# Start-up reordering of the fused SSD / SGU / PEER kernel: dt tables interleaved with the first SSD tiles, loads split over two DMA queues, and projections carried across stage boundaries

A Trainium2 kernel in raw Bass, reviewed for correctness before it was run.

## The reference

~~~python
import math
import jax, jax.numpy as jnp
from jax import lax
import numpy as np
D_MODEL = 2048
BATCH = 1
SEQ = 512
DEPTH = 1
DEC_BATCH = 8
DEC_SEQ = 1
PAST_LEN = 4096
PAGE_SIZE = 128
SSD_EXPAND = 2
D_INNER = SSD_EXPAND * D_MODEL
SSD_HEADDIM = 64
SSD_HEADS = D_INNER // SSD_HEADDIM
SSD_GROUPS = 8
SSD_STATE = 128
SSD_CONV = 4
SSD_CHUNK = 128
CONV_DIM = D_INNER + 2 * SSD_GROUPS * SSD_STATE
MLP_CHUNK = 128
D_GATE = D_MODEL
MLP_GROUPS = 16
MLP_GROUP_DIM = D_GATE // MLP_GROUPS
PEER_HEADS = 8
PEER_KEYS = 128
PEER_EXPERTS = PEER_KEYS * PEER_KEYS
PEER_DKEY = 256
PEER_TOPK = 16
PEER_BLOCK = 128
DN_ALPHA = (2.0 * DEPTH) ** 0.25
DN_BETA = (8.0 * DEPTH) ** -0.25
LN_EPS = 1e-5
RMS_EPS = 1e-5
D_IN_PROJ = D_INNER + CONV_DIM + SSD_HEADS + 2 * D_GATE + 2 * D_MODEL
IN_SPLITS = (D_INNER, D_INNER + CONV_DIM, D_INNER + CONV_DIM + SSD_HEADS,
             D_INNER + CONV_DIM + SSD_HEADS + 2 * D_GATE)
kernel_name = "hybrid_ssd_chunkmlp_peer_step"
def layer_norm(x, g, b):
    xf = x.astype(jnp.float32)
    mu = jnp.mean(xf, axis=-1, keepdims=True)
    xc = xf - mu
    var = jnp.mean(xc * xc, axis=-1, keepdims=True)
    return (xc * lax.rsqrt(var + LN_EPS) * g + b).astype(x.dtype)
def causal_conv(xbc, conv_state, conv_w, conv_b):
    L = xbc.shape[1]
    xp = jnp.concatenate([conv_state.astype(xbc.dtype), xbc], axis=1)
    out = conv_b + sum(xp[:, k:k + L] * conv_w[k] for k in range(SSD_CONV))
    return out, xp[:, L:]
def ssd_scan(xh, dt, A, Bm, Cm, init_state):
    b, L = xh.shape[:2]
    G, R, P, N = SSD_GROUPS, SSD_HEADS // SSD_GROUPS, SSD_HEADDIM, SSD_STATE
    Q = min(SSD_CHUNK, L)
    Lp = -(-L // Q) * Q
    nc = Lp // Q
    pad = Lp - L
    f32 = jnp.float32
    xh = jnp.pad(xh.astype(f32), ((0, 0), (0, pad), (0, 0), (0, 0)))
    dt = jnp.pad(dt.astype(f32), ((0, 0), (0, pad), (0, 0)))
    Bm = jnp.pad(Bm.astype(f32), ((0, 0), (0, pad), (0, 0), (0, 0)))
    Cm = jnp.pad(Cm.astype(f32), ((0, 0), (0, pad), (0, 0), (0, 0)))
    x_c = xh.reshape(b, nc, Q, G, R, P)
    dt_c = dt.reshape(b, nc, Q, G, R)
    B_c = Bm.reshape(b, nc, Q, G, N)
    C_c = Cm.reshape(b, nc, Q, G, N)
    acum = jnp.cumsum(dt_c * A.reshape(G, R), axis=2)
    xdt = x_c * dt_c[..., None]
    seg = acum[:, :, :, None] - acum[:, :, None, :]
    causal = jnp.tril(jnp.ones((Q, Q), dtype=bool))[None, None, :, :, None, None]
    decay = jnp.exp(jnp.where(causal, seg, -jnp.inf))
    cb = jnp.einsum('bcign,bcjgn->bcijg', C_c, B_c)
    y_diag = jnp.einsum('bcijg,bcijgr,bcjgrp->bcigrp', cb, decay, xdt)
    decay_to_end = jnp.exp(acum[:, :, -1:] - acum)
    chunk_states = jnp.einsum('bcjgn,bcjgr,bcjgrp->bcgrpn', B_c, decay_to_end, xdt)
    chunk_decay = jnp.exp(acum[:, :, -1])
    def step(carry, inp):
        st, dcy = inp
        return carry * dcy[..., None, None] + st, carry
    init = init_state.astype(f32).reshape(b, G, R, P, N)
    final, states_in = lax.scan(step, init, (jnp.moveaxis(chunk_states, 1, 0),
                                             jnp.moveaxis(chunk_decay, 1, 0)))
    states_in = jnp.moveaxis(states_in, 0, 1)
    y_off = jnp.einsum('bcign,bcgrpn,bcigr->bcigrp', C_c, states_in, jnp.exp(acum))
    y = (y_diag + y_off).reshape(b, Lp, SSD_HEADS, P)[:, :L]
    return y, final.reshape(b, SSD_HEADS, P, N).astype(init_state.dtype)
def ssd_branch(z, xbc, dt_raw, conv_state, ssm_state, conv_w, conv_b, dt_bias, a_log, d_skip, norm_w):
    b, L = z.shape[:2]
    xbc_c, new_conv = causal_conv(xbc, conv_state, conv_w, conv_b)
    xbc_c = jax.nn.silu(xbc_c)
    xs, Bm, Cm = jnp.split(xbc_c, (D_INNER, D_INNER + SSD_GROUPS * SSD_STATE), axis=-1)
    dt = jax.nn.softplus(dt_raw.astype(jnp.float32) + dt_bias.astype(jnp.float32))
    A = -jnp.exp(a_log.astype(jnp.float32))
    xh = xs.reshape(b, L, SSD_HEADS, SSD_HEADDIM)
    y, new_ssm = ssd_scan(xh, dt, A, Bm.reshape(b, L, SSD_GROUPS, SSD_STATE),
                          Cm.reshape(b, L, SSD_GROUPS, SSD_STATE), ssm_state)
    y = y + d_skip.astype(jnp.float32)[:, None] * xh.astype(jnp.float32)
    yg = (y.reshape(b, L, D_INNER) * jax.nn.silu(z.astype(jnp.float32)))
    yg = yg.reshape(b, L, SSD_GROUPS, D_INNER // SSD_GROUPS)
    yg = yg * lax.rsqrt(jnp.mean(yg * yg, axis=-1, keepdims=True) + RMS_EPS)
    y_out = (yg.reshape(b, L, D_INNER) * norm_w).astype(z.dtype)
    return y_out, new_conv, new_ssm
def chunk_sgu_branch(uv, ln_g, ln_b, w_s, b_s):
    b, L = uv.shape[:2]
    uv = jax.nn.gelu(uv, approximate=False)
    u, v = jnp.split(uv, 2, axis=-1)
    v = layer_norm(v, ln_g, ln_b)
    Lp = -(-L // MLP_CHUNK) * MLP_CHUNK
    nc = Lp // MLP_CHUNK
    vc = jnp.pad(v, ((0, 0), (0, Lp - L), (0, 0))).reshape(b, nc, MLP_CHUNK, MLP_GROUPS, MLP_GROUP_DIM)
    w = w_s * jnp.tril(jnp.ones((MLP_CHUNK, MLP_CHUNK), dtype=w_s.dtype))
    s = jnp.einsum('gij,bcjgd->bcigd', w, vc) + b_s.T[None, None, :, :, None]
    s = s.reshape(b, Lp, D_GATE)[:, :L]
    n_last = L - MLP_CHUNK * ((L - 1) // MLP_CHUNK)
    return u * s, v[:, L - n_last:]
def peer(h, w_q, sub_keys, u_tab, v_tab):
    b, L, D = h.shape
    T = b * L
    t = h.reshape(T, D)
    K = PEER_TOPK
    q = (t @ w_q).astype(jnp.float32).reshape(T, PEER_HEADS, 2, PEER_DKEY // 2)
    s = jnp.einsum('thsd,hskd->thsk', q, sub_keys.astype(jnp.float32))
    top_s, top_i = lax.top_k(s, K)
    cand = (top_s[:, :, 0, :, None] + top_s[:, :, 1, None, :]).reshape(T, PEER_HEADS, K * K)
    best_s, best_c = lax.top_k(cand, K)
    i1 = jnp.take_along_axis(top_i[:, :, 0], best_c // K, axis=-1)
    i2 = jnp.take_along_axis(top_i[:, :, 1], best_c % K, axis=-1)
    expert = i1 * PEER_KEYS + i2
    gate = jax.nn.softmax(best_s, axis=-1).astype(h.dtype)
    nb = -(-T // PEER_BLOCK)
    Tp = nb * PEER_BLOCK
    pad = Tp - T
    t_b = jnp.pad(t, ((0, pad), (0, 0))).reshape(nb, PEER_BLOCK, D)
    e_b = jnp.pad(expert, ((0, pad), (0, 0), (0, 0))).reshape(nb, PEER_BLOCK, PEER_HEADS, K)
    g_b = jnp.pad(gate, ((0, pad), (0, 0), (0, 0))).reshape(nb, PEER_BLOCK, PEER_HEADS, K)
    def block(args):
        tb, eb, gb = args
        ue = u_tab[eb]
        ve = v_tab[eb]
        act = jax.nn.gelu(jnp.einsum('td,thkd->thk', tb, ue), approximate=False)
        return jnp.einsum('thk,thkd->td', gb * act, ve)
    out = lax.map(block, (t_b, e_b, g_b))
    return out.reshape(Tp, D)[:T].reshape(b, L, D)
def trunk(x, conv_states, ssm_states, w_in, conv_w, conv_b, dt_bias, a_log, d_skip, ssd_norm_w,
          sgu_ln_g, sgu_ln_b, sgu_w, sgu_b, w_branch_a, w_branch_b, w_out, ln1_g, ln1_b,
          peer_wq, peer_keys, peer_u, peer_v, ln2_g, ln2_b):
    new_conv, new_ssm, new_v = [], [], []
    for i in range(DEPTH):
        proj = x @ w_in[i]
        z, xbc, dt_raw, uv, gates = jnp.split(proj, IN_SPLITS, axis=-1)
        y_a, c_i, s_i = ssd_branch(z, xbc, dt_raw, conv_states[i], ssm_states[i], conv_w[i], conv_b[i],
                                   dt_bias[i], a_log[i], d_skip[i], ssd_norm_w[i])
        y_b, v_i = chunk_sgu_branch(uv, sgu_ln_g[i], sgu_ln_b[i], sgu_w[i], sgu_b[i])
        g_a, g_b = jnp.split(jax.nn.sigmoid(gates), 2, axis=-1)
        merged = g_a * (y_a @ w_branch_a[i]) + g_b * (y_b @ w_branch_b[i])
        mix = merged @ w_out[i]
        h = layer_norm(DN_ALPHA * x + mix, ln1_g[i], ln1_b[i])
        x = layer_norm(DN_ALPHA * h + peer(h, peer_wq[i], peer_keys[i], peer_u[i], peer_v[i]),
                       ln2_g[i], ln2_b[i])
        new_conv.append(c_i)
        new_ssm.append(s_i)
        new_v.append(v_i)
    return x, jnp.stack(new_conv), jnp.stack(new_ssm), jnp.stack(new_v)
def setup_inputs(seed: int = 0) -> dict:
    key = jax.random.key(seed)
    ks = jax.random.split(key, 32)
    nrm = lambda k, shape, s: jax.random.normal(k, shape, jnp.float32) * s
    dt0 = jnp.exp(jax.random.uniform(ks[5], (DEPTH, SSD_HEADS), jnp.float32,
                                     minval=math.log(1e-3), maxval=math.log(1e-1)))
    return {
        "x_prompt": nrm(ks[0], (BATCH, SEQ, D_MODEL), 1.0),
        "x_sample": nrm(ks[1], (DEC_BATCH, DEC_SEQ, D_MODEL), 1.0),
        "state_conv": nrm(ks[2], (DEPTH, DEC_BATCH, SSD_CONV - 1, CONV_DIM), 1.0),
        "state_ssm": nrm(ks[3], (DEPTH, DEC_BATCH, SSD_HEADS, SSD_HEADDIM, SSD_STATE), 0.5),
        "w_in": nrm(ks[4], (DEPTH, D_MODEL, D_IN_PROJ), D_MODEL ** -0.5),
        "conv_w": nrm(ks[6], (DEPTH, SSD_CONV, CONV_DIM), SSD_CONV ** -0.5),
        "conv_b": nrm(ks[7], (DEPTH, CONV_DIM), 0.01),
        "dt_bias": dt0 + jnp.log(-jnp.expm1(-dt0)),
        "a_log": jnp.log(jax.random.uniform(ks[8], (DEPTH, SSD_HEADS), jnp.float32, minval=1.0, maxval=16.0)),
        "d_skip": 1.0 + nrm(ks[9], (DEPTH, SSD_HEADS), 0.1),
        "ssd_norm_w": 1.0 + nrm(ks[10], (DEPTH, D_INNER), 0.01),
        "sgu_ln_g": 1.0 + nrm(ks[11], (DEPTH, D_GATE), 0.01),
        "sgu_ln_b": nrm(ks[12], (DEPTH, D_GATE), 0.01),
        "sgu_w": nrm(ks[13], (DEPTH, MLP_GROUPS, MLP_CHUNK, MLP_CHUNK), MLP_CHUNK ** -0.5),
        "sgu_b": 1.0 + nrm(ks[14], (DEPTH, MLP_GROUPS, MLP_CHUNK), 0.01),
        "w_branch_a": nrm(ks[15], (DEPTH, D_INNER, D_MODEL), D_INNER ** -0.5),
        "w_branch_b": nrm(ks[16], (DEPTH, D_GATE, D_MODEL), D_GATE ** -0.5),
        "w_out": nrm(ks[17], (DEPTH, D_MODEL, D_MODEL), DN_BETA * D_MODEL ** -0.5),
        "ln1_g": 1.0 + nrm(ks[18], (DEPTH, D_MODEL), 0.01),
        "ln1_b": nrm(ks[19], (DEPTH, D_MODEL), 0.01),
        "peer_wq": nrm(ks[20], (DEPTH, D_MODEL, PEER_HEADS * PEER_DKEY), D_MODEL ** -0.5),
        "peer_keys": nrm(ks[21], (DEPTH, PEER_HEADS, 2, PEER_KEYS, PEER_DKEY // 2), (PEER_DKEY // 2) ** -0.5),
        "peer_u": nrm(ks[22], (DEPTH, PEER_EXPERTS, D_MODEL), D_MODEL ** -0.5),
        "peer_v": nrm(ks[23], (DEPTH, PEER_EXPERTS, D_MODEL), DN_BETA),
        "ln2_g": 1.0 + nrm(ks[24], (DEPTH, D_MODEL), 0.01),
        "ln2_b": nrm(ks[25], (DEPTH, D_MODEL), 0.01),
    }
def reference(x_prompt, x_sample, state_conv, state_ssm, w_in, conv_w, conv_b, dt_bias, a_log, d_skip,
              ssd_norm_w, sgu_ln_g, sgu_ln_b, sgu_w, sgu_b, w_branch_a, w_branch_b, w_out, ln1_g, ln1_b,
              peer_wq, peer_keys, peer_u, peer_v, ln2_g, ln2_b):
    b_p = x_prompt.shape[0]
    conv0 = jnp.zeros((DEPTH, b_p, SSD_CONV - 1, CONV_DIM), x_prompt.dtype)
    ssm0 = jnp.zeros((DEPTH, b_p, SSD_HEADS, SSD_HEADDIM, SSD_STATE), state_ssm.dtype)
    y_prompt, conv_prompt, ssm_prompt, sgu_v_prompt = trunk(
        x_prompt, conv0, ssm0, w_in, conv_w, conv_b, dt_bias, a_log, d_skip, ssd_norm_w,
        sgu_ln_g, sgu_ln_b, sgu_w, sgu_b, w_branch_a, w_branch_b, w_out, ln1_g, ln1_b,
        peer_wq, peer_keys, peer_u, peer_v, ln2_g, ln2_b)
    y_sample, conv_sample, ssm_sample, sgu_v_sample = trunk(
        x_sample, state_conv, state_ssm, w_in, conv_w, conv_b, dt_bias, a_log, d_skip, ssd_norm_w,
        sgu_ln_g, sgu_ln_b, sgu_w, sgu_b, w_branch_a, w_branch_b, w_out, ln1_g, ln1_b,
        peer_wq, peer_keys, peer_u, peer_v, ln2_g, ln2_b)
    return (y_prompt, y_sample, conv_prompt, ssm_prompt, sgu_v_prompt, conv_sample, ssm_sample, sgu_v_sample)
_drawn_inputs = setup_inputs
def setup_inputs(seed=0):
    import zlib
    import numpy as np
    out = dict(_drawn_inputs(seed))
    spreads = {}
    factors = {'conv_b': 3.528,
     'ssd_norm_w': 16.986,
     'sgu_ln_g': 52.691,
     'sgu_ln_b': 20.497,
     'sgu_b': 15.404,
     'ln2_g': 177.221,
     'ln2_b': 171.273}
    for name, (base, spread) in spreads.items():
        noise = np.random.default_rng([zlib.crc32(name.encode()), seed]).standard_normal(out[name].shape)
        drawn = base * np.exp(spread * noise) if base else spread * noise
        out[name] = __import__('jax').numpy.asarray(drawn.astype(out[name].dtype))
    for name, factor in factors.items():
        out[name] = (out[name] * factor).astype(out[name].dtype)
    return out
~~~

## The kernel before

This version passed the check below.

Parts that the change does not touch are left out, as marked.

~~~python
from contextlib import ExitStack
import numpy as np
import concourse.bass as bass
from concourse import mybir
F32 = mybir.dt.float32
U32 = mybir.dt.uint32
ALU = mybir.AluOpType
ACT = mybir.ActivationFunctionType
AX_X = mybir.AxisListType.X
P = 128
D = 2048
KB = D // P
TP = 512
NS = 8
T = TP + NS
H2 = T // 2
CH = 4
G = 8
HG = 8
HD = 64
NH = G * HG
GT = HG * HD // P
NST = 128
CT = 2 + GT
FT = D // P
EPS = 1e-5
ALPHA = 2.0 ** 0.25
PH = 8
TOPK = 16
NEG = -3.0e38
WCOLS = KB * P
N_SSD = G * (CT + GT)
O_V = N_SSD
O_U = O_V + FT
O_GATE = O_U + FT
O_BR = O_GATE + 2 * FT
O_OUT = O_BR + 3 * FT
O_Q = O_OUT + FT
N_TILES = O_Q + FT
ORDER = list(range(O_GATE))
# ... lines 41 to 46 left out
P_GB, P_GA, P_WB, P_WA = O_GATE, O_GATE + FT, O_GATE + 2 * FT, O_GATE + 3 * FT
P_OUT, P_Q = O_OUT, O_Q
N_GROUPS = N_TILES - FT
PASS_CHUNKS = ((0, 2), (2, 2))
PASSES = len(PASS_CHUNKS)
RINGS = (3, 3)
RING = max(RINGS)
BLOCK_PASS = [i for i, (first, count) in enumerate(PASS_CHUNKS) for _ in range(count)]
GP_B = CT * 4
GP_NW = GP_B + CT
GP_D = GP_NW + GT
GP_N = GP_D + GT
SLOTS = 2 * P
LAG = 6
STEPS_B = (13, 20, 16, 32, 15, 32, 16, 3, 18)
EARLY = 2
SHARED = 4
YB, MA = 3 * HG * P, 4 * HG * P
# ... lines 65 to 171 left out
class Samples:
    BUFS = 3
# ... lines 174 to 184 left out
    def begin(self, k, name, first=0):
# ... lines 186 to 188 left out
        self.bc_in, self.ready, self.summed = (k.sem(f"{name}_smp_{m}") for m in ("bc_in", "ready", "summed"))
    def load(self, pool, v):
        r = v - self.first
        if r >= self.BUFS:
# ... lines 193 to 235 left out
class Experts:
    def __init__(self, k, small, big, lag):
# ... lines 238 to 249 left out
        sem = lambda n: k.nc.alloc_semaphore(name=f"ex_{n}")
# ... lines 251 to 385 left out
class Kernel:
    def __init__(self, nc, a, o):
        self.nc, self.a, self.o = nc, a, o
    def sem(self, name):
        handle = self.nc.alloc_semaphore(name=f"{name}_{self.phase}")
# ... lines 391 to 402 left out
    def region(self, part):
# ... lines 404 to 412 left out
        return cut
    def load_weight(self, sp, p):
        while self.loaded < PASSES * N_TILES and self.loaded - RINGS[self.loaded // N_TILES] <= p:
            q = self.loaded
# ... lines 417 to 442 left out
    def plan(self):
# ... lines 444 to 462 left out
        return at
    def steps(self, ps, *key):
        return self.at.get((ps.i,) + key, ())
    def span(self, ps, *names):
        return [s for key, r in self.at.items() if key[0] == ps.i and key[1] in names for s in r]
    def build(self):
# ... lines 469 to 471 left out
        self.w_in = [[nc.alloc_semaphore(name=f"w_in{j}{half}") for half in "ab"] for j in range(RING)]
        self.half_used = nc.alloc_semaphore(name="w_half_used")
        self.free = [nc.alloc_semaphore(name=f"bank_free{j}") for j in range(2)]
        self.w_used = nc.alloc_semaphore(name="w_used")
        self.head_done, self.gate_done = nc.alloc_semaphore(name="head_done"), nc.alloc_semaphore(name="gate_done")
        self.state_dram = nc.dram_tensor("state_carry", [G, P, HG * HD], F32).ap()
        self.acum_dram = nc.dram_tensor("acum_rows_dram", [CH * NH, P], F32).ap()
        self.bc_dram = nc.dram_tensor("smp_bc_dram", [G, 2, NS, P], F32).ap()
        self.h_dram = nc.dram_tensor("h_sample", [NS, D], F32).ap()
        self.ys = [nc.dram_tensor(f"acts_by_token{i}", [P, G * GT, count * P + (NS if i == 0 else 0)], F32).ap()
                   for i, (first, count) in enumerate(PASS_CHUNKS)]
        self.x_rows = nc.dram_tensor("x_rows", [P, KB * P * PASS_CHUNKS[-1][1]], F32).ap()
# ... lines 484 to 492 left out
        self.x_next, self.v_out = nc.alloc_semaphore(name="x_next"), nc.alloc_semaphore(name="v_out")
        self.last_out = nc.alloc_semaphore(name="last_out")
        with self.root:
            sb = lambda name, shape, dt=F32: self.root.enter_context(nc.sbuf_tensor(name, shape, dt))
# ... lines 497 to 503 left out
            self.psum = self.root.enter_context(nc.psum_tensor("psum", [P, 8, 512], F32))
# ... lines 505 to 516 left out
            with ExitStack() as gemm:
                gs = lambda name, shape: gemm.enter_context(nc.sbuf_tensor(name, shape, F32))
# ... lines 519 to 529 left out
    def first_pass(self, ps, rows_a):
        with ExitStack() as st:
            sb = lambda name, shape: st.enter_context(self.nc.sbuf_tensor(name, shape, F32))
            cut, every = self.region(flat(rows_a)), KB * ps.n
            xs, yb, m_acts = cut(KB, ps.n), cut(max(YB, every)), self.late[:, 0:max(MA, every)]
            spare = self.shared[:, 0:max(MA, every)]
            late = flat(rows_a)[:, KB * ps.n:KB * (ps.n + TP - ps.np)].rearrange("p (k t) -> p k t", k=KB)
            self.make = self.tables(xs, late)
            self.smp = Samples(self, cut, sb)
            self.one_pass(ps, xs, spare, yb, m_acts, None)
    def later_pass(self, ps, ex):
        with ExitStack() as st:
            sb = lambda name, shape: st.enter_context(self.nc.sbuf_tensor(f"{name}{ps.i}", shape, F32))[:]
            xs = self.region(self.shared[:])(KB, ps.n)
            yb, m_acts = sb("branch_b", [P, max(YB, KB * ps.n)]), self.late[:, 0:max(MA, KB * ps.n)]
            self.one_pass(ps, xs, flat(self.htok[:, CH - 2:CH, :]), yb, m_acts, ex)
    def one_pass(self, ps, xs, spare, yb, m_acts, ex):
        for stage in (lambda st: self.ssd(st, ps, xs, spare, yb, m_acts, ex),
                      lambda st: self.sgu(st, ps, xs, spare, yb, m_acts, ex),
                      lambda st: self.back(st, ps, xs, spare, yb, m_acts, ex)):
            with ExitStack() as st:
                stage(st)
# ... lines 552 to 555 left out
    def stage_block(self, ex):
        return self.nc.Block(no_gpsimd_drain=ex is not None)
    def load_x(self, sp, ps, xs, done):
        sp.dma_start(xs[:, :, 0:ps.np], self.a["xT"][:, :, ps.first:ps.first + ps.np]).then_inc(done, 16)
        if ps.smp:
            sp.dma_start(xs[:, :, ps.np:ps.n], self.a["xT"][:, :, TP:T]).then_inc(done, 16)
    def tables(self, xs, xb):
        nc, a = self.nc, self.a
        tab, stab = self.dt_tab, self.dt_smp
        NC = CH * NH
        W = NC + NS
        n0, NA = self.pass_a.np, self.pass_a.n
        cut = self.region(flat(self.htok[:]))
        wdt = cut(KB, NH)
        rows = cut(2 * NH + 2)
        v = {n: cut(W) for n in ("x", "n", "u", "w", "l", "d", "m", "t")}
        dtA, acum, dte = cut(W), cut(NC), cut(NC)
        arow = cut(NH + 1)
        diag = cut(2, NS * NH)[0:NH].rearrange("p s (b h) -> p s b h", b=NS)
        eA = cut(NS)
        dts = cut(T)[0:NH]
        arows = cut(2, P)
        in_sem, x_in, xb_in, par_in, made, pord = (
            self.sem("t_" + n) for n in ("in", "x_in", "xb_in", "par_in", "made", "pool"))
        head_done, head_copied, proj_done, sums_done, spread_done = (
            self.sem("t_" + n) for n in ("head", "head_copied", "proj", "sums", "spread"))
        rate_ready, u_ready, ln_ready, decay_ready = (self.sem("t_" + n) for n in ("rate", "u", "ln", "decay"))
        neg_ready, w_ready, dtA_ready, gap_ready, diag_ready, acum_ready, rows_turned, rows_ready, rows_out = (
            self.sem("t_" + n) for n in ("neg", "w", "dtA", "gap", "diag", "acum", "rows_turned", "rows_ready",
                                         "rows_out"))
        dt = v["t"]
        dth, dtp, ac, bcs = self.bank[5:7], self.bank[7], self.bank[2], self.bank[3:5]
        def load(sp):
            sp.dma_start(wdt[:], a["w_dt"]).then_inc(x_in, 16)
            self.load_x(sp, self.pass_a, xs, x_in)
            sp.dma_start(xb, a["xT"][:, :, n0:TP]).then_inc(xb_in, 16)
            sp.dma_start(rows[:], a["dt_rows"]).then_inc(in_sem, 16)
            self.load_weight(sp, -1)
            sp.dma_start(self.lnp[:], a["ln_cols"]).then_inc(par_in, 16)
            sp.dma_start(self.gp[:], a["g_par"].rearrange("g p n -> p g n")).then_inc(par_in, 16)
        def keep_rows(sp):
            sp.wait_ge(rows_ready, 1)
            sp.dma_start(self.acum_dram.rearrange("(k p) i -> p k i", k=2), arows[:]).then_inc(rows_out, 16)
            sp.wait_ge(rows_out, 16)
        def constants(pool):
            o = Chain(pool, pord)
            pool.memset(self.ident[:], 0.0)
            pool.memset(self.ones[:], 1.0)
            pool.memset(self.onesD[:], 1.0 / D)
            pool.memset(self.onesG[:], 1.0 / (GT * P))
            o(pool.memset(self.eps[:], EPS))
            pool.affine_select(out=self.ident[:], in_=self.ident[:], compare_op=ALU.not_equal,
                               fill=1.0, base=0, pattern=[[1, P]], channel_multiplier=-1)
            pool.affine_select(out=self.triu[:], in_=self.ones[:], compare_op=ALU.is_ge,
                               fill=0.0, base=0, pattern=[[1, P]],
                               channel_multiplier=-1).then_inc(made, 1)
            o(pool.iota(self.iota[:], pattern=[[1, TOPK]], base=0, channel_multiplier=0,
                        allow_small_or_imprecise_dtypes=True))
        def projections(pe):
            pe.wait_ge(x_in, 48)
            for k in range(KB):
                last = pe.matmul(dth[0][0:NH, 0:NA], wdt[:, k, :], xs[:, k, :],
                                 start=(k == 0), stop=(k == KB - 1))
            last.then_inc(head_done, 1)
            pe.wait_ge(xb_in, 16)
            for k in range(KB):
                last = pe.matmul(dth[1][0:NH, 0:TP - n0], wdt[:, k, :], xb[:, k, :],
                                 start=(k == 0), stop=(k == KB - 1))
            last.then_inc(head_done, 1)
            pe.wait_ge(made, 1)
            pe.wait_ge(head_copied, 3)
            for c in range(CH):
                last = pe.transpose(dtp[:, c * NH:(c + 1) * NH], dts[:, c * P:(c + 1) * P],
                                    self.ident[0:NH, 0:NH])
            last.then_inc(proj_done, 1)
        def totals(pe):
            pe.wait_ge(dtA_ready, 1)
            pe.matmul(ac[:, 0:NC], self.triu[:], dtA[:, 0:NC], start=True, stop=True)
            pe.matmul(ac[:, NC:2 * NC], self.ones[:], dtA[:, 0:NC],
                      start=True, stop=True).then_inc(sums_done, 1)
        def turn_rows(pe):
            pe.wait_ge(acum_ready, 1)
            for k in range(2):
                last = pe.transpose(self.bank[6][:, k * P:(k + 1) * P], v["n"][:, k * P:(k + 1) * P],
                                    self.ident[:])
            last.then_inc(rows_turned, 1)
        def spread(pe):
            pe.wait_ge(diag_ready, 1)
            for s in range(2):
                last = pe.matmul(bcs[s][:, 0:NS * NH], self.ones[0:NH, :],
                                 diag[:, s].rearrange("p b h -> p (b h)"), start=True, stop=True)
            last.then_inc(spread_done, 1)
        def rates(act):
            act.wait_ge(in_sem, 16)
            act.activation(arow[:, 0:NH], rows[:, NH:2 * NH], ACT.Exp)
            act.activation(arow[:, NH:NH + 1], rows[:, 2 * NH + 1:2 * NH + 2],
                           ACT.Exp).then_inc(rate_ready, 1)
            act.wait_ge(head_done, 1)
            act.copy(dts[:, 0:n0], dth[0][0:NH, 0:n0]).then_inc(head_copied, 1)
            act.copy(dts[:, TP:T], dth[0][0:NH, n0:NA]).then_inc(head_copied, 1)
            act.wait_ge(head_done, 2)
            act.copy(dts[:, n0:TP], dth[1][0:NH, 0:TP - n0]).then_inc(head_copied, 1)
            act.wait_ge(neg_ready, 1)
            act.activation(v["u"][:], v["n"][:], ACT.Exp).then_inc(u_ready, 1)
            act.wait_ge(w_ready, 1)
            act.activation(v["l"][:], v["w"][:], ACT.Ln).then_inc(ln_ready, 1)
            act.wait_ge(par_in, 32)
        def decays(act):
            act.wait_ge(gap_ready, 1)
            act.activation(dte[:], acum[:], ACT.Exp)
        def rows_and_decay(act):
            act.wait_ge(rows_turned, 1)
            act.copy(flat(arows[:]), self.bank[6][:, 0:2 * P]).then_inc(rows_ready, 1)
            act.activation(eA[0:NH, :], dtA[0:NH, NC:W], ACT.Exp).then_inc(decay_ready, 1)
        def steps(dve, o):
            x = v["x"]
            o(dve.memset(x[:], 0.0))
            dve.wait_ge(proj_done, 1)
            dve.wait_ge(in_sem, 16)
            dve.tensor_tensor(x[:, 0:NC].rearrange("p (c h) -> p c h", c=CH),
                              dtp[:, 0:NC].rearrange("p (c h) -> p c h", c=CH),
                              mid(rows[:, 0:NH], 1, CH), ALU.add)
            o(dve.tensor_scalar(x[0:NH, NC:W], dts[:, TP:T], rows[0:NH, 2 * NH:2 * NH + 1],
                                None, ALU.add))
            dve.scalar_tensor_tensor(out=v["n"][:], in0=x[:], scalar=-1.0, in1=x[:],
# ... lines 681 to 695 left out
            o(dve.tensor_scalar(v["w"][:, 0:NH + 1], arow[:], -1.0, None, ALU.mult))
            dve.tensor_scalar(dtA[0:NH, NC:W], dt[0:NH, NC:W], v["w"][0:NH, NH:NH + 1],
                              None, ALU.mult)
            dve.tensor_tensor(dtA[:, 0:NC].rearrange("p (c h) -> p c h", c=CH),
                              dt[:, 0:NC].rearrange("p (c h) -> p c h", c=CH),
                              mid(v["w"][:, 0:NH], 1, CH), ALU.mult).then_inc(dtA_ready, 1)
        def fill(dve, o):
            dve.wait_ge(sums_done, 1)
            dve.wait_ge(dtA_ready, 1)
            dve.tensor_copy(v["n"][:, 0:NC], ac[:, 0:NC]).then_inc(acum_ready, 1)
            dve.wait_ge(acum_ready, 1)
            dve.tensor_tensor(acum[:], ac[:, NC:2 * NC], v["n"][:, 0:NC],
                              ALU.subtract).then_inc(gap_ready, 1)
            dve.wait_ge(decay_ready, 1)
            o(dve.tensor_tensor(dte[:], dte[:], dt[:, 0:NC], ALU.mult))
            for kind, src in enumerate((dt, dte, v["n"], dtA)):
                for c in range(CH):
                    dve.tensor_copy(tab[:, :, kind, c, :],
                                    src[:, c * NH:(c + 1) * NH].rearrange("p (g h) -> p g h", g=G))
            for s, src in enumerate((dt[0:NH, NC:W], eA[0:NH, :])):
                last = dve.tensor_tensor(diag[:, s], mid(self.ident[0:NH, 0:NH], 1, NS),
                                         bc(src, NH), ALU.mult)
            last.then_inc(diag_ready, 1)
        def fill_samples(dve, o):
            dve.wait_ge(spread_done, 1)
            for s in range(2):
                src = bcs[s][:, 0:NS * NH].rearrange("p (b g t w) -> p g t w b", b=NS, g=G, w=2)
                for g in range(G):
                    for w in range(2):
                        last = dve.tensor_copy(stab[w * HD:(w + 1) * HD, g, s],
                                               src[w * HD:(w + 1) * HD, g, :, w, :])
            o(last)
        return dict(load=load, keep_rows=keep_rows, constants=constants, projections=projections, totals=totals,
                    turn_rows=turn_rows, spread=spread, rates=rates, decays=decays, rows_and_decay=rows_and_decay,
                    steps=steps, fill=fill, fill_samples=fill_samples)
    def ssd(self, st, ps, xs, spare, yb, m_acts, ex):
        nc, a, out = self.nc, self.a, self.o
        tab, stab, gp, n, np_, nc_ = self.dt_tab, self.dt_smp, self.gp, ps.n, ps.np, ps.nc
        NT = CT + GT
        make = self.make
        smp = self.smp if ps.smp else None
        sb = lambda name, shape, dt=F32: st.enter_context(nc.sbuf_tensor(f"{name}{ps.i}", shape, dt))
        cut = self.region(spare)
        L2, eA2 = cut(2, HG, P), cut(2, HG, P)
# ... lines 740 to 749 left out
        S = sb("state", [P, 2, HG, HD])
# ... lines 751 to 755 left out
        S_ = lambda *names: [self.sem("s_" + m) for m in names]
# ... lines 757 to 772 left out
        with self.stage_block(ex) as block:
            @block.sync
            def _(sp):
# ... lines 776 to 793 left out
                    src = self.acum_dram[r:r + HG].rearrange("h i -> (h i)").unsqueeze(0).to_broadcast([P, HG * P])
                    sp.dma_start(flat(arow[:, c % 2]), src).then_inc(arow_in[c % 2], 16)
                if ps.i == 0:
                    make["load"](sp)
                for g in range(2):
                    load_state(g)
                for g in range(G):
                    for t in range(NT):
                        self.load_weight(sp, pos(g, t))
                        if ps.i == 0 and g == 0 and t == 1:
                            make["keep_rows"](sp)
                        if t == 5 and ps.smp:
                            sp.wait_ge(bc_ready, g + 1)
                            sp.dma_start(self.bc_dram[g].rearrange("m b n -> b m n"), bcs[:]).then_inc(bc_out, 16)
                        if t == 1:
                            load_arow(g, 0)
                        if t == 4 and nc_ > 1:
                            load_arow(g, 1)
                        if t == 5 and g > 0:
                            store_y(g - 1)
                            store_state(g - 1)
                        if t == 7 and g > 0:
                            load_state(g + 1)
                store_y(G - 1)
# ... lines 818 to 824 left out
            def _(pe):
                def project(g, t):
                    self.gemm(pe, pos(g, t), grp(g, t), xs, n)
                def turn_bc(g):
                    pe.wait_ge(silu_done, CT * g + 2)
# ... lines 830 to 858 left out
                        last = pe.matmul(rmsb[:, 0:np_], self.onesG[:], xg[:, t, :],
                                         start=(t == 0), stop=(t == GT - 1))
                    last.then_inc(rms_done, 1)
                if ps.i > 0:
                    pe.wait_ge(self.x_next, 16 * ps.i)
                else:
                    make["projections"](pe)
                project(0, 0)
                if ps.i == 0:
                    make["totals"](pe)
                for g in range(G):
                    project(g, 1)
                    if g > 0:
                        rms(g - 1)
                    elif ps.i == 0:
                        make["turn_rows"](pe)
                    project(g, 2)
                    if ps.i == 0 and g == 0:
                        make["spread"](pe)
                    project(g, 3)
                    if ps.smp:
                        turn_bc(g)
                    project(g, 4)
                    project(g, 5)
                    project(g, CT)
                    chunk_a(g, 0)
                    project(g, CT + 1)
                    project(g, CT + 2)
                    if nc_ > 1:
                        chunk_b(g, 0)
                        chunk_a(g, 1)
                    project(g, CT + 3)
                    if nc_ == 1:
                        chunk_b(g, 0)
                    if g < G - 1:
                        project(g + 1, 0)
                    if nc_ > 1:
                        chunk_b(g, 1)
                rms(G - 1)
            @block.scalar
            def _(act):
                def evac(g, t):
                    e = CT * g + t
                    r, src = raw[:, e % 2, :], self.bank[grp(g, t) % 2]
                    if e >= 2:
                        act.wait_ge(conv_done, e - 1)
                    if ps.i > 0:
                        act.copy(r[:, 0:3], self.carry[:, ps.i - 1, g, t, :])
# ... lines 907 to 915 left out
                    act.mul(acc[:, e % 2, 0:np_], r[:, 0:np_], gp[:, g, 4 * t:4 * t + 1]).then_inc(tap_done, 1)
                def silu(g, t):
                    e = CT * g + t
                    dst = (bT, cT)[t] if t < 2 else xg[:, t - 2, :]
# ... lines 920 to 944 left out
                def decay(g, q):
                    c = nc_ * g + q
                    L, eA, r = L2[:, c % 2], eA2[:, c % 2], arow[:, c % 2]
                    act.wait_ge(arow_in[c % 2], 16 * (c // 2 + 1))
                    if c >= 2:
# ... lines 950 to 953 left out
                    last.then_inc(gap_done, 1)
                    act.activation(flat(eA), flat(r), ACT.Exp)
                    act.wait_ge(gap_done, c + 1)
                    act.activation(flat(L), flat(L), ACT.Exp, scale=-1.0).then_inc(exp_done, 1)
                def sqrt(g):
                    act.wait_ge(rms_done, g + 1)
                    act.activation(root[:], rmsb[:, 0:np_], ACT.Sqrt, bias=self.eps[:]).then_inc(root_ready, 1)
                def expert(g, c):
                    for s in self.steps(ps, "ssd", g, c):
                        ex.gelus(act, s)
                if ps.i == 0:
                    make["rates"](act)
                    act.wait_ge(raw_zero, 1)
                evac(0, 0)
                if ps.i == 0:
                    make["decays"](act)
                for g in range(G):
                    evac(g, 1)
                    if ps.i == 0 and g == 0:
                        make["rows_and_decay"](act)
                    silu(g, 0)
                    expert(g, 0)
                    if g > 0:
                        sqrt(g - 1)
                    evac(g, 2)
                    silu(g, 1)
                    expert(g, 1)
                    evac(g, 3)
                    silu(g, 2)
                    expert(g, 2)
                    if ps.smp:
                        keep_bc(g)
                    evac(g, 4)
                    silu(g, 3)
                    expert(g, 3)
                    evac(g, 5)
                    silu(g, 4)
                    expert(g, 4)
                    if ps.last and g == G - 1:
                        self.wait_bank_read(act, grp(g, 5))
                        act.dma_start(out["conv_prompt"].rearrange("g p t k -> p g t k"),
                                      self.carry[:, ps.i]).then_inc(carry_out, 16)
                    silu(g, 5)
                    silu_z(g, 0)
                    decay(g, 0)
# ... lines 999 to 1006 left out
                    if g < G - 1:
                        evac(g + 1, 0)
                    act.wait_ge(gated, g + 1)
                    act.activation(flat(xg), flat(yg[:, g % 2]), ACT.Square).then_inc(squared, 1)
# ... lines 1011 to 1013 left out
            def _(dve):
                o = Chain(dve, dord)
                if ps.i == 0:
                    dve.memset(raw[:, 0, 0:3], 0.0)
                    dve.memset(raw[:, 1, 0:3], 0.0).then_inc(raw_zero, 1)
                    make["steps"](dve, o)
                def conv(g, t):
                    e = CT * g + t
# ... lines 1022 to 1046 left out
                def weigh(g, q):
                    c = nc_ * g + q
                    L, eA = L2[:, c % 2], eA2[:, c % 2]
                    dve.wait_ge(exp_done, c + 1)
                    dve.wait_ge(a_read, c + 1)
                    o(dve.tensor_copy(cdec[:], eA[:, :, P - 1]))
                    dve.tensor_tensor(L, L, mid(cbm[:], 1, HG), ALU.mult)
                    dve.tensor_tensor(eA, eA, mid(cT[:, q * P:(q + 1) * P], 1, HG), ALU.mult).then_inc(m_ready, 1)
                def next_state(g, q):
                    s = S[:, g % 2]
# ... lines 1057 to 1222 left out
    def sgu(self, st, ps, xs, spare, yb, m_acts, ex):
        nc, a, out, n, np_, nc_ = self.nc, self.a, self.o, ps.n, ps.np, ps.nc
        yb = self.region(yb)(KB, n)
        sb = lambda name, shape, dt=F32: st.enter_context(nc.sbuf_tensor(f"{name}{ps.i}", shape, dt))
# ... lines 1227 to 1233 left out
        S_ = lambda *names: [self.sem("g_" + m) for m in names]
# ... lines 1235 to 1243 left out
        with self.stage_block(ex) as block:
            @block.sync
            def _(sp):
                sp.dma_start(ws, a["sgu_wT"]).then_inc(w_in, 16)
                for m in range(4):
                    self.load_weight(sp, ps.pos + O_V + m )
                sp.wait_ge(self.last_out, 32 * (ps.i + 1))
                sp.dma_start(bs, a["sgu_b"]).then_inc(b_in, 16)
                sp.dma_start(w0[:], a["sgu_first"]).then_inc(w0_in, 16)
                for m in range(4, 2 * FT):
                    self.load_weight(sp, ps.pos + O_V + m )
                    if smp and m == FT + 14:
                        sp.wait_ge(smp_done, 1)
# ... lines 1257 to 1265 left out
            if smp:
                @block.gpsimd
                def _(pool):
                    o = Chain(pool, pord)
                    first, stop = GT * (G - 1), GT * G
                    smp.load(pool, first)
                    smp.load(pool, first + 1)
                    smp.load_bc(pool, G - 1)
                    for v in range(first, stop):
                        smp.unit(pool, o, v, stop)
                    smp.stored(pool)
            @block.tensor
            def _(pe):
                def project(m):
                    self.gemm(pe, ps.pos + O_V + m, ps.grp + O_V + m, xs, n)
                for m in range(FT):
                    project(m)
                    if m > 0 and not ps.smp:
                        self.ln_mean(pe, ps, v, m - 1, ln)
                if ps.smp:
                    self.ln_spread(pe, ps, 2, root[:], ln["added"], ln["mean"])
                else:
                    self.ln_mean(pe, ps, v, FT - 1, ln)
                project(FT)
                project(FT + 1)
                if ps.smp:
                    self.ln_spread(pe, ps, 3, yb[:, 0, :], ln["folded"], ln["summed"])
                else:
                    self.ln_var(pe, ps, yb, ln)
                for m in range(FT):
                    pe.wait_ge(ln["normed"], m + 1)
                    if m >= 2:
                        pe.wait_ge(tok_ready, m - 1)
                    for c in range(nc_):
                        last = pe.transpose(tb[m % 2][:, c * P:(c + 1) * P], v[:, m, c * P:(c + 1) * P],
                                            self.ident[:])
                    last.then_inc(turned, 1)
                    if m + 2 < FT:
                        project(FT + m + 2)
                    pe.wait_ge(tok_ready, m + 1)
                    pe.wait_ge(masked, 1)
                    if m >= 2:
                        pe.wait_ge(mix_read, m - 1)
                    for c in range(nc_):
                        last = pe.matmul(mb[m % 2][:, c * P:(c + 1) * P], vtok[:, m % 2, c * P:(c + 1) * P],
                                         ws[:, m, :], start=True, stop=True)
                    last.then_inc(mixed, 1)
                    if smp and m == 9:
# ... lines 1314 to 1319 left out
            def _(act):
                def experts(key, m):
                    for s in self.steps(ps, key, m):
                        ex.gelus(act, s)
                def gelu_u(m):
# ... lines 1325 to 1358 left out
            def _(dve):
                o = Chain(dve, dord) if ps.smp else None
                def experts(key, m):
                    for s in self.steps(ps, key, m):
                        ex.step(dve, s)
                dve.wait_ge(w_in, 16)
# ... lines 1365 to 1401 left out
    def back(self, st, ps, xs, spare, yb, m_acts, ex):
        nc, a, n, nc_ = self.nc, self.a, ps.n, ps.nc
        pick = ps.i == 1
        HH = 2 * PH
        sb = lambda name, shape, dt=F32: st.enter_context(nc.sbuf_tensor(f"{name}{ps.i}", shape, dt))
# ... lines 1407 to 1427 left out
        S_ = lambda *names: [self.sem("b_" + m) for m in names]
# ... lines 1429 to 1440 left out
        G_GB, G_GA, G_WB, G_WA = (ps.grp + x for x in (P_GB, P_GA, P_WB, P_WA))
        G_OUT, G_Q = G_WA + FT, G_WA + 2 * FT
# ... lines 1443 to 1445 left out
        with self.stage_block(ex) as block:
            @block.sync
            def _(sp):
# ... lines 1449 to 1453 left out
                for p in range(ps.pos + P_GB, ps.pos + P_GA):
                    self.load_weight(sp, p )
                if pick:
                    sp.wait_ge(smp_chosen, 1)
# ... lines 1458 to 1460 left out
                for p in range(ps.pos + P_GA, ps.pos + P_WB):
                    self.load_weight(sp, p )
                load_ya(xs, 1)
                for p in range(ps.pos + P_WB, ps.pos + P_WA):
                    self.load_weight(sp, p )
                load_ya(yb, 0)
                for p in range(ps.pos + P_WA, ps.pos + P_OUT):
                    self.load_weight(sp, p )
                if ps.last:
                    sp.dma_start(xs.rearrange("p k t -> p (k t)"), self.x_rows).then_inc(x_in, 16)
                else:
                    self.load_x(sp, ps, xs, x_in)
                if not ps.last:
                    nxt = self.passes[ps.i + 1]
                    sp.wait_ge(merge_done, FT)
                    self.load_x(sp, nxt, self.region(self.shared[:])(KB, nxt.n), self.x_next)
                sp.dma_start(keys, a["keys"]).then_inc(keys_in, 16)
                for p in range(ps.pos + P_OUT, ps.pos + N_TILES):
                    self.load_weight(sp, p )
                if not ps.last:
                    sp.wait_ge(self.x_next, 16)
# ... lines 1482 to 1492 left out
            def _(pool):
# ... lines 1494 to 1498 left out
                for c in range(2 * FT):
# ... lines 1500 to 1506 left out
                    if pick and c == 9:
                        pool.wait_ge(inverted, 1)
                        smp.shares(pool, 0, smp.gate).then_inc(smp_chosen, 1)
                    for s in self.steps(ps, "gate", c):
                        ex.rows(pool, s)
                if ex:
# ... lines 1513 to 1520 left out
                for m in range(FT):
                    p = m // 2
                    if pick:
# ... lines 1524 to 1526 left out
                        if m in (7, 10):
                            gates(m // 3 - 2)
                    elif m % 2 == 1:
                        heads(p)
                        if p > 0:
                            gates(p - 1)
                        pool.wait_ge(self.head_done, p + 1)
                    for s in self.steps(ps, "q", m):
                        ex.rows(pool, s)
                if not pick:
                    gates(PH - 1)
            @block.tensor
            def _(pe):
                def project(p, grp, x, **more):
                    self.gemm(pe, ps.pos + p, grp, x, n, **more)
                for m in range(FT):
                    project(P_GB + m, G_GB + m, xs)
                for m in range(FT):
                    project(P_GA + m, G_GA + m, xs)
                if pick:
                    pe.wait_ge(smp_in, 32)
                    pe.transpose(tb[0][:, 0:NS], esmp, self.ident[0:NS, 0:NS])
                    pe.transpose(tb[0][:, NS:2 * NS], gsmp, self.ident[0:NS, 0:NS]).then_inc(smp_turned, 1)
                for m in range(FT):
                    project(P_WB + m, G_WB + m, yb)
                for m in range(FT):
                    project(P_WA + 2 * m, G_WA + m, xs, stop=False,
                            x_ready=(lambda k: (ya_in[4 + k // 4], 16)) if m == 0 else None)
                    project(P_WA + 2 * m + 1, G_WA + m, yb, start=False,
                            x_ready=(lambda k: (ya_in[k // 4], 16)) if m == 0 else None)
                for m in range(FT):
                    project(P_OUT + m, G_OUT + m, merged,
                            x_ready=(lambda k: (merge_done, k + 1)) if m == 0 else None)
                    if m > 0 and not ps.smp:
# ... lines 1561 to 1588 left out
                for m in range(FT):
                    project(P_Q + m, G_Q + m, h,
                            x_ready=(lambda k: (ln["normed"], k + 1)) if m == 0 else None)
                    if m > 0:
# ... lines 1593 to 1597 left out
            def _(act):
                o = Chain(act, aord)
                def experts(key, m):
                    for s in self.steps(ps, key, m):
                        ex.gelus(act, s)
                for c in range(2 * FT):
# ... lines 1604 to 1656 left out
            def _(dve):
# ... lines 1658 to 1686 left out
                for m in range(FT):
# ... lines 1688 to 1697 left out
                    experts("wa", m)
                dve.wait_ge(x_in, 16 * x_parts)
                for m in range(FT):
                    dve.wait_ge(self.w_used, ps.pos + P_OUT + m + 1)
# ... lines 1702 to 1743 left out
    def tail(self, acc0, ex):
# ... lines 1745 to 1747 left out
        with ExitStack() as st:
            sb = lambda name, shape, dt=F32: st.enter_context(nc.sbuf_tensor(name, shape, dt))
# ... lines 1750 to 1761 left out
            S_ = lambda *names: [self.sem("e_" + m) for m in names]
# ... lines 1763 to 1778 left out
            with nc.Block() as block:
# ... lines 1780 to 1823 left out
                def _(pe):
                    def spread(s):
                        b = s - smp0
                        pe.wait_ge(hs_in, 16)
# ... lines 1828 to 1934 left out
def build_program(nc, arrays, outputs):
    a = {n: nc.dram_tensor("in_" + n, v.shape, F32, kind="ExternalInput").ap() for n, v in arrays.items()}
    o = {n: nc.dram_tensor("out_" + n, shape, F32, kind="ExternalOutput").ap() for n, shape in outputs.items()}
    k = Kernel(nc, a, o)
    k.ys = nc.dram_tensor("branch_acts", [G * GT + FT, P, T], F32).ap()
    k.gates_dram = nc.dram_tensor("branch_gates", [2 * FT, P, T], F32).ap()
    k.build()
OUTPUTS = {
# ... lines 1943 to 2027 left out
~~~

## The change

The change shortens the time before the first weight tile is projected and removes tensor-engine idle time at stage boundaries. Input loads are split between the sync and scalar queues, with weights moved ahead of the small `dt_rows` table. The second half of the dt head projection is interleaved with the first SSD tiles instead of running ahead of them, and the running sums, the row transposes and the sample spread each come two tiles later among those tiles. At the end of the SSD and SGU stages the tensor engine also projects the first two tiles of the next stage, so those stages start from tile 2.

~~~diff
--- before.py
+++ after.py
@@ -586,14 +586,16 @@
         dt = v["t"]
         dth, dtp, ac, bcs = self.bank[5:7], self.bank[7], self.bank[2], self.bank[3:5]
         def load(sp):
             sp.dma_start(wdt[:], a["w_dt"]).then_inc(x_in, 16)
-            self.load_x(sp, self.pass_a, xs, x_in)
-            sp.dma_start(xb, a["xT"][:, :, n0:TP]).then_inc(xb_in, 16)
+            sp.dma_start(xs[:, :, 0:n0], a["xT"][:, :, 0:n0]).then_inc(x_in, 16)
+            self.load_weight(sp, -1)
             sp.dma_start(rows[:], a["dt_rows"]).then_inc(in_sem, 16)
-            self.load_weight(sp, -1)
             sp.dma_start(self.lnp[:], a["ln_cols"]).then_inc(par_in, 16)
             sp.dma_start(self.gp[:], a["g_par"].rearrange("g p n -> p g n")).then_inc(par_in, 16)
+        def load_rest(act):
+            act.dma_start(xs[:, :, n0:NA], a["xT"][:, :, TP:T]).then_inc(x_in, 16)
+            act.dma_start(xb, a["xT"][:, :, n0:TP]).then_inc(xb_in, 16)
         def keep_rows(sp):
             sp.wait_ge(rows_ready, 1)
             sp.dma_start(self.acum_dram.rearrange("(k p) i -> p k i", k=2), arows[:]).then_inc(rows_out, 16)
             sp.wait_ge(rows_out, 16)
@@ -616,8 +618,9 @@
             for k in range(KB):
                 last = pe.matmul(dth[0][0:NH, 0:NA], wdt[:, k, :], xs[:, k, :],
                                  start=(k == 0), stop=(k == KB - 1))
             last.then_inc(head_done, 1)
+        def later_projections(pe):
             pe.wait_ge(xb_in, 16)
             for k in range(KB):
                 last = pe.matmul(dth[1][0:NH, 0:TP - n0], wdt[:, k, :], xb[:, k, :],
                                  start=(k == 0), stop=(k == KB - 1))
@@ -652,8 +655,9 @@
                            ACT.Exp).then_inc(rate_ready, 1)
             act.wait_ge(head_done, 1)
             act.copy(dts[:, 0:n0], dth[0][0:NH, 0:n0]).then_inc(head_copied, 1)
             act.copy(dts[:, TP:T], dth[0][0:NH, n0:NA]).then_inc(head_copied, 1)
+        def later_rates(act):
             act.wait_ge(head_done, 2)
             act.copy(dts[:, n0:TP], dth[1][0:NH, 0:TP - n0]).then_inc(head_copied, 1)
             act.wait_ge(neg_ready, 1)
             act.activation(v["u"][:], v["n"][:], ACT.Exp).then_inc(u_ready, 1)
@@ -662,12 +666,12 @@
             act.wait_ge(par_in, 32)
         def decays(act):
             act.wait_ge(gap_ready, 1)
             act.activation(dte[:], acum[:], ACT.Exp)
-        def rows_and_decay(act):
+            act.activation(eA[0:NH, :], dtA[0:NH, NC:W], ACT.Exp).then_inc(decay_ready, 1)
+        def turned_rows(act):
             act.wait_ge(rows_turned, 1)
             act.copy(flat(arows[:]), self.bank[6][:, 0:2 * P]).then_inc(rows_ready, 1)
-            act.activation(eA[0:NH, :], dtA[0:NH, NC:W], ACT.Exp).then_inc(decay_ready, 1)
         def steps(dve, o):
             x = v["x"]
             o(dve.memset(x[:], 0.0))
             dve.wait_ge(proj_done, 1)
@@ -724,11 +728,12 @@
                     for w in range(2):
                         last = dve.tensor_copy(stab[w * HD:(w + 1) * HD, g, s],
                                                src[w * HD:(w + 1) * HD, g, :, w, :])
             o(last)
-        return dict(load=load, keep_rows=keep_rows, constants=constants, projections=projections, totals=totals,
-                    turn_rows=turn_rows, spread=spread, rates=rates, decays=decays, rows_and_decay=rows_and_decay,
-                    steps=steps, fill=fill, fill_samples=fill_samples)
+        return dict(load=load, load_rest=load_rest, keep_rows=keep_rows, constants=constants, projections=projections,
+                    later_projections=later_projections, totals=totals, turn_rows=turn_rows, spread=spread, rates=rates,
+                    later_rates=later_rates, decays=decays, turned_rows=turned_rows, steps=steps, fill=fill,
+                    fill_samples=fill_samples)
     def ssd(self, st, ps, xs, spare, yb, m_acts, ex):
         nc, a, out = self.nc, self.a, self.o
         tab, stab, gp, n, np_, nc_ = self.dt_tab, self.dt_smp, self.gp, ps.n, ps.np, ps.nc
         NT = CT + GT
@@ -799,14 +804,14 @@
                     load_state(g)
                 for g in range(G):
                     for t in range(NT):
                         self.load_weight(sp, pos(g, t))
-                        if ps.i == 0 and g == 0 and t == 1:
+                        if ps.i == 0 and g == 0 and t == 2:
                             make["keep_rows"](sp)
                         if t == 5 and ps.smp:
                             sp.wait_ge(bc_ready, g + 1)
                             sp.dma_start(self.bc_dram[g].rearrange("m b n -> b m n"), bcs[:]).then_inc(bc_out, 16)
-                        if t == 1:
+                        if t == (2 if ps.i == 0 and g == 0 else 1):
                             load_arow(g, 0)
                         if t == 4 and nc_ > 1:
                             load_arow(g, 1)
                         if t == 5 and g > 0:
@@ -864,22 +869,24 @@
                 else:
                     make["projections"](pe)
                 project(0, 0)
                 if ps.i == 0:
-                    make["totals"](pe)
+                    make["later_projections"](pe)
                 for g in range(G):
                     project(g, 1)
                     if g > 0:
                         rms(g - 1)
-                    elif ps.i == 0:
-                        make["turn_rows"](pe)
                     project(g, 2)
                     if ps.i == 0 and g == 0:
-                        make["spread"](pe)
+                        make["totals"](pe)
                     project(g, 3)
+                    if ps.i == 0 and g == 0:
+                        make["turn_rows"](pe)
                     if ps.smp:
                         turn_bc(g)
                     project(g, 4)
+                    if ps.i == 0 and g == 0:
+                        make["spread"](pe)
                     project(g, 5)
                     project(g, CT)
                     chunk_a(g, 0)
                     project(g, CT + 1)
@@ -889,12 +896,12 @@
                         chunk_a(g, 1)
                     project(g, CT + 3)
                     if nc_ == 1:
                         chunk_b(g, 0)
-                    if g < G - 1:
-                        project(g + 1, 0)
+                    project(g + 1, 0)
                     if nc_ > 1:
                         chunk_b(g, 1)
+                project(G, 1)
                 rms(G - 1)
             @block.scalar
             def _(act):
                 def evac(g, t):
@@ -961,22 +968,29 @@
                 def expert(g, c):
                     for s in self.steps(ps, "ssd", g, c):
                         ex.gelus(act, s)
                 if ps.i == 0:
+                    make["load_rest"](act)
                     make["rates"](act)
                     act.wait_ge(raw_zero, 1)
-                evac(0, 0)
-                if ps.i == 0:
+                    evac(0, 0)
+                    make["later_rates"](act)
+                    evac(0, 1)
                     make["decays"](act)
+                    silu(0, 0)
+                    evac(0, 2)
+                    make["turned_rows"](act)
+                else:
+                    evac(0, 0)
                 for g in range(G):
-                    evac(g, 1)
-                    if ps.i == 0 and g == 0:
-                        make["rows_and_decay"](act)
-                    silu(g, 0)
+                    if ps.i > 0 or g > 0:
+                        evac(g, 1)
+                        silu(g, 0)
                     expert(g, 0)
                     if g > 0:
                         sqrt(g - 1)
-                    evac(g, 2)
+                    if ps.i > 0 or g > 0:
+                        evac(g, 2)
                     silu(g, 1)
                     expert(g, 1)
                     evac(g, 3)
                     silu(g, 2)
@@ -1278,9 +1292,10 @@
             def _(pe):
                 def project(m):
                     self.gemm(pe, ps.pos + O_V + m, ps.grp + O_V + m, xs, n)
                 for m in range(FT):
-                    project(m)
+                    if m >= 2:
+                        project(m)
                     if m > 0 and not ps.smp:
                         self.ln_mean(pe, ps, v, m - 1, ln)
                 if ps.smp:
                     self.ln_spread(pe, ps, 2, root[:], ln["added"], ln["mean"])
@@ -1299,10 +1314,9 @@
                     for c in range(nc_):
                         last = pe.transpose(tb[m % 2][:, c * P:(c + 1) * P], v[:, m, c * P:(c + 1) * P],
                                             self.ident[:])
                     last.then_inc(turned, 1)
-                    if m + 2 < FT:
-                        project(FT + m + 2)
+                    project(FT + m + 2)
                     pe.wait_ge(tok_ready, m + 1)
                     pe.wait_ge(masked, 1)
                     if m >= 2:
                         pe.wait_ge(mix_read, m - 1)
@@ -1538,9 +1552,9 @@
             @block.tensor
             def _(pe):
                 def project(p, grp, x, **more):
                     self.gemm(pe, ps.pos + p, grp, x, n, **more)
-                for m in range(FT):
+                for m in range(2, FT):
                     project(P_GB + m, G_GB + m, xs)
                 for m in range(FT):
                     project(P_GA + m, G_GA + m, xs)
                 if pick:
~~~

## The check

The check is the build for the chip, then a run in the instruction-level simulator with its race detector on. The run must end, and the outputs must be finite and agree with the reference within bounds. The ways it can end:

A. it passes
B. a data race: two accesses to the same memory (SBUF, PSUM or DRAM) that nothing orders, a PSUM bank conflict among them
C. a semaphore race: a wait that different increments can meet, or an increment or clear that is not ordered with a wait and can change what the wait sees
D. deadlock or hang: instructions wait on each other for ever, whether the build finds the cycle, the simulator stops, or the run times out
E. NaN or inf turns up in an output or on the way
F. wrong values: finite, but they differ from the reference by more than the check allows
G. a read of memory that was never written or still holds another tile's data, or an access out of bounds
H. the build refuses the kernel: no space, an operand or instruction that the hardware rules do not allow, or a check of the builder such as low-precision accumulation
I. the chip stops the program with an error

## The review, before the run

**x_in.** `wdt` and `xs[:, :, 0:n0]` on sync plus `xs[:, :, n0:NA]` on scalar give 16 × 3 = 48, which `pe.wait_ge(x_in, 48)` covers in full. `xb_in` has one increment, waited for at 16. Safe.

**Stage hand-over.** NT = 6 + 4 = 10. With linear positions, `project(G, 0)` and `project(G, 1)` are tiles O_V and O_V+1.
- The SSD sync loop ends at p = O_V−1 and loads while `loaded - 3 <= p`, so up to O_V+2.
- In SGU, `project(FT + m + 2)` for m = 14, 15 gives O_GATE and O_GATE+1. Tile O_GATE+1 is loaded at m = FT+14, before the `smp_done` wait.
- Banks follow the existing two-bank alternation. SGU starts at `m >= 2` and back at `range(2, FT)`, so no tile is projected twice. Safe.

**Table cycle.**
- `totals` follows `project(0,2)`, which needs only `evac(0,0)` to free its bank.
- `fill` waits for `sums_done`, then for `decay_ready`. That increment now sits in `decays`, directly behind `gap_ready`, so it does not depend on `rows_turned`.
- `turn_rows` follows `project(0,3)`, which needs `evac(0,1)`; that is issued before `decays`.
- `keep_rows` at t == 2 comes after weights up to tile 5 are requested, so it cannot starve tile 3. `load_arow(0,0)` moves behind it.
- One residue: `spread` now follows `turn_bc(0)`, which waits for two silus. Vector's `fill_samples` must therefore stand after `conv(0,1)`. That line is not shown.

**PSUM.** Bank 6 holds `dth[1]`, then the turned rows. The dt transposes wait for `head_copied` 3 before `turn_rows` can run. The scalar copy of bank 6 precedes `silu(0,1)`, so `turn_bc` cannot overtake it. The banks of `turn_bc` against `bcs` (3, 4) cannot be checked from the shown code.

**xb lifetime.** In pass 0, `late` starts at KB·n = 4224, the same offset as `yb`. `evac(0,0)` now runs before the `xb` matmuls are known to be finished. `raw` cannot be there, since its memset was already unordered with the `xb` load and the old version passed. `acc` is probably a separate allocation, but that is not shown.

**Parameter table `gp`: least trusted.** It is written by `sp.dma_start(self.gp[:], ...).then_inc(par_in, 16)`. Before the change, `rates` ended in `act.wait_ge(par_in, 32)`, ahead of every `evac`. The split leaves that wait at the end of `later_rates`. The new scalar order is:

`load_rest`, `rates`, wait `raw_zero`, `evac(0, 0)`, `later_rates`, `evac(0, 1)`.

`evac(0,0)` ends in `act.mul(acc[:, e % 2, 0:np_], r[:, 0:np_], gp[:, g, 4 * t:4 * t + 1])`, so it reads `gp` before the only visible wait on that load.

Other possible orderings do not close the gap:
- `par_in` is local to `tables`, so the hidden lines of `evac` cannot wait on it by name.
- Waiting for the projected bank proves `x_in` and the weight semaphores, not `par_in`.
- `head_done` 1 proves only `x_in`; `rate_ready` rests on `in_sem`; `raw_zero` is a vector memset.
- Weights are issued ahead of `gp` on the same queue. The Trainium skill's page "DMA: Bandwidth & Descriptors" says DMAs on one queue are not ordered by issue, and that only the full completion increment shows the data has landed. Even queue order would help the wrong way round here.

`conv(0,0)` on vector probably inherits the hole. Its `tap_done` 1 comes from `evac(0,0)`, and the `ln_ready` that `steps` consumes is raised before the `par_in` wait. From `evac(0,1)` on, the order is sound.

The race detector should report the `gp` load against the scalar read. If the load happens to land late, the multiplier is unwritten memory, so NaN is the second way it could show.

Chances: A 5%, B 80%, C 1%, D 5%, E 3%, F 1%, G 4%, H 1%, I 0%.

Forecast: B

## The result

The version read memory that it had not written, or went out of bounds.

~~~text
RuntimeError: Attempt to read data for sbuf tensor g_par (id: 28) accessed memory that's uninitialized
~~~

## The repair

A later version passed the same check. Against the failing version:

~~~diff
--- before.py
+++ after.py
@@ -650,26 +650,26 @@
             last.then_inc(spread_done, 1)
         def rates(act):
             act.wait_ge(in_sem, 16)
             act.activation(arow[:, 0:NH], rows[:, NH:2 * NH], ACT.Exp)
             act.activation(arow[:, NH:NH + 1], rows[:, 2 * NH + 1:2 * NH + 2],
                            ACT.Exp).then_inc(rate_ready, 1)
             act.wait_ge(head_done, 1)
             act.copy(dts[:, 0:n0], dth[0][0:NH, 0:n0]).then_inc(head_copied, 1)
             act.copy(dts[:, TP:T], dth[0][0:NH, n0:NA]).then_inc(head_copied, 1)
+            act.wait_ge(par_in, 32)
         def later_rates(act):
             act.wait_ge(head_done, 2)
             act.copy(dts[:, n0:TP], dth[1][0:NH, 0:TP - n0]).then_inc(head_copied, 1)
             act.wait_ge(neg_ready, 1)
             act.activation(v["u"][:], v["n"][:], ACT.Exp).then_inc(u_ready, 1)
             act.wait_ge(w_ready, 1)
             act.activation(v["l"][:], v["w"][:], ACT.Ln).then_inc(ln_ready, 1)
-            act.wait_ge(par_in, 32)
         def decays(act):
             act.wait_ge(gap_ready, 1)
             act.activation(dte[:], acum[:], ACT.Exp)
             act.activation(eA[0:NH, :], dtA[0:NH, NC:W], ACT.Exp).then_inc(decay_ready, 1)
         def turned_rows(act):
             act.wait_ge(rows_turned, 1)
             act.copy(flat(arows[:]), self.bank[6][:, 0:2 * P]).then_inc(rows_ready, 1)
         def steps(dve, o):
             x = v["x"]
~~~

## Which parts matter

Each of these was run through the same check:

- only the part of the repair at lines 659 to 659 (from `def later_rates(act):`) of the failing version: passed the check
- only the part of the repair at lines 666 to 666 (from `act.wait_ge(par_in, 32)`) of the failing version: read memory that it had not written, or went out of bounds, as before

## Why

The fault is a wait that the change left behind the first reader it used to protect.

The table is loaded on the sync queue by `sp.dma_start(self.gp[:], a["g_par"].rearrange("g p n -> p g n")).then_inc(par_in, 16)`. It shares `par_in` with the `self.lnp` load, so 32 means both have landed. The only wait on that count in the printed code is scalar's `act.wait_ge(par_in, 32)`. `par_in` is a local name of `tables`.

Before the change, that wait was the last line of `rates`. Scalar ran `make["rates"](act)`, then waited for `raw_zero`, then ran `evac(0, 0)`, so every evacuation came after the load.

The change cut `rates` in two with `def later_rates(act):`, and the wait went with the second half. It also moved `evac(0, 0)` between the halves. Scalar's order became `load_rest`, `rates`, `raw_zero`, `evac(0, 0)`, `later_rates`.

`evac(0, 0)` ends in `act.mul(acc[:, e % 2, 0:np_], r[:, 0:np_], gp[:, g, 4 * t:4 * t + 1])`, which for g = 0, t = 0 reads `gp[:, 0, 0:1]`. The waits that scalar is known to have passed by then prove other things:
- `in_sem` proves `rows`.
- `head_done` 1 rests on `x_in`.
- `raw_zero` is a vector memset.
- The projected bank, whose wait is not printed, needs weight tile 0.

None of these covers `gp`, the last transfer that `load` issues. `self.load_weight(sp, -1)` comes ahead of it. Its condition `self.loaded - RINGS[...] <= p` with a ring of 3 lets tiles 0, 1 and 2 through. On the tensor engine, `project(0, 0)` no longer waits for the second head projection, the three `head_copied` increments and the dt transposes. The bank can therefore be ready sooner.

Nothing in the printed code writes `gp` before this load. A read that overtakes it therefore finds bytes never written, and the simulator stopped with "Attempt to read data for sbuf tensor g_par (id: 28) accessed memory that's uninitialized".

The repair puts `act.wait_ge(par_in, 32)` at the end of `rates` and removes it from `later_rates`. The part runs decide between the two:
- The added wait alone, just before `def later_rates(act):`, passed.
- The removal alone failed as before. It takes away the only visible wait and adds none.

The added line is a cure, not a silencer. Scalar is now held until both parameter loads have landed, before any `evac`. With it in place the old wait is already met when reached, so removing it is tidying. The load split, the moved table steps and the tiles projected across stages stand unaltered in the version with only that line added. They passed this check.

The message names the tensor but not the reading instruction. Scalar's `act.mul` in `evac(0, 0)` is the first visible reader that lost its wait. The body of `conv` is not printed, so a vector read of `gp` cannot be excluded by the message alone. The output also does not say whether the race detector would have reported the same pair had the load landed earlier. That is not run.

## On a chip

Yes, when the load is late: scalar would multiply the first tile by whatever SBUF held at that address, which can give wrong values; nothing in the code would notice it. This rests on the code, which has no wait there, and on the Trainium skill's page "DMA: Bandwidth & Descriptors", by which only the full completion increment shows that the data has landed. It was not run on a chip, and whether the load loses there depends on timing.

## The review in hindsight

The review named the cause and chose another letter. It picked `gp` as the least trusted place, followed `act.wait_ge(par_in, 32)` into `later_rates`, and went through the remaining waits to show that none of them covers the load. All of that holds.

The step that went wrong is "The race detector should report the `gp` load against the scalar read. If the load happens to land late, the multiplier is unwritten memory, so NaN is the second way it could show." It treated a late load as the side case, and expected NaN from it instead of a refused read. G got 4%.

The code had the means to weigh this. The visible code gives `gp` only one writer, so a read that comes too early finds nothing older in the buffer. The load is also the last that `load` issues, behind three weight tiles by the ring condition. The review noted that the weights go ahead of `gp` and that queue order "would help the wrong way round", but did not carry this into the choice of letter.

Its other doubts were `fill_samples` behind `turn_bc`, the banks of `turn_bc` against `bcs`, and `acc` against `xb`. None stopped the run in which only the wait was added.

## What to carry to other kernels

When a helper is cut in two so that other work can run between the halves, list every wait in it and find the first reader each one protected, including readers outside the helper that relied on its last line. Each wait must still run before that reader. If the missing wait guards the first and only load of a buffer, expect an uninitialised read as readily as a race report, above all when the load is issued last.
